# Rework of the seven-product FFN down projection: early weight loads, new PSUM bank assignment, and closing additions carried into the next group

A Trainium2 kernel in Tile, reviewed for correctness before it was run.

## The reference

~~~python
import jax
import jax.numpy as jnp
from jax import lax
import numpy as np
D_MODEL = 1024
BATCH = 1
SEQ = 512
DEPTH = 2
N_A_LAYERS = DEPTH // 2
N_B_LAYERS = DEPTH - N_A_LAYERS
HEAD_DIM = 64
MIX_WIDTH = D_MODEL
MEM_HEADS = 4
MEM_WIDTH = MEM_HEADS * HEAD_DIM
MAIN_WIDTH = MIX_WIDTH - MEM_WIDTH
CHUNK = 128
A_GROUPS = 6
A_GROUP_DIM = MAIN_WIDTH // A_GROUPS
FOX_HEADS = MAIN_WIDTH // HEAD_DIM
Q_BLOCK = 128
N_MEM = 256
D_FF = -(-8 * D_MODEL // (3 * 256)) * 256
RMS_EPS = 1e-6
LN_EPS = 1e-5
FORGET_BIAS = 4.0
kernel_name = "yoco_gmlp_fox_memory_hybrid"
def rmsnorm(x, g):
    xf = x.astype(jnp.float32)
    y = xf * lax.rsqrt(jnp.mean(xf * xf, axis=-1, keepdims=True) + RMS_EPS)
    return (y * g.astype(jnp.float32)).astype(x.dtype)
def layernorm(x, g, b):
    xf = x.astype(jnp.float32)
    mu = jnp.mean(xf, axis=-1, keepdims=True)
    xc = xf - mu
    y = xc * lax.rsqrt(jnp.mean(xc * xc, axis=-1, keepdims=True) + LN_EPS)
    return (y * g.astype(jnp.float32) + b.astype(jnp.float32)).astype(x.dtype)
def memory_attention(q_mem, mem_n, w_mem_kv):
    B, S, _ = q_mem.shape
    M = mem_n.shape[1]
    k, v = jnp.split(mem_n @ w_mem_kv, 2, axis=-1)
    q = q_mem.reshape(B, S, MEM_HEADS, HEAD_DIM)
    k = k.reshape(B, M, MEM_HEADS, HEAD_DIM)
    v = v.reshape(B, M, MEM_HEADS, HEAD_DIM)
    logits = jnp.einsum('bshd,bmhd->bhsm', q, k).astype(jnp.float32) * (HEAD_DIM ** -0.5)
    p = jax.nn.softmax(logits, axis=-1).astype(v.dtype)
    o = jnp.einsum('bhsm,bmhd->bshd', p, v)
    return o.reshape(B, S, MEM_WIDTH)
def chunked_spatial_gating(u, v, w_s, b_s, ln_g, ln_b):
    B, S, _ = u.shape
    u = jax.nn.gelu(u)
    v = layernorm(jax.nn.gelu(v), ln_g, ln_b)
    nc = S // CHUNK
    vc = v.reshape(B, nc, CHUNK, A_GROUPS, A_GROUP_DIM)
    mask = jnp.tril(jnp.ones((CHUNK, CHUNK), dtype=bool))
    w = jnp.where(mask[None], w_s, jnp.zeros((), w_s.dtype))
    s = jnp.einsum('gts,bcsgd->bctgd', w, vc) + b_s.T[None, None, :, :, None]
    return u * s.reshape(B, S, MAIN_WIDTH)
def forgetting_attention(q, k, v, log_f):
    B, S, H, Dh = q.shape
    c = jnp.cumsum(log_f, axis=1)
    cT = c.transpose(0, 2, 1)
    nb = S // Q_BLOCK
    qb = q.reshape(B, nb, Q_BLOCK, H, Dh).transpose(1, 0, 2, 3, 4)
    cb = cT.reshape(B, H, nb, Q_BLOCK).transpose(2, 0, 1, 3)
    kpos = jnp.arange(S)
    scale = Dh ** -0.5
    def block(args):
        i, qi, ci = args
        qpos = i * Q_BLOCK + jnp.arange(Q_BLOCK)
        logits = jnp.einsum('bthd,bshd->bhts', qi, k).astype(jnp.float32) * scale
        logits = logits + ci[..., :, None] - cT[..., None, :]
        mask = kpos[None, :] <= qpos[:, None]
        logits = jnp.where(mask, logits, -jnp.inf)
        p = jax.nn.softmax(logits, axis=-1).astype(v.dtype)
        return jnp.einsum('bhts,bshd->bthd', p, v)
    o = lax.map(block, (jnp.arange(nb), qb, cb))
    return o.transpose(1, 0, 2, 3, 4).reshape(B, S, H * Dh)
def setup_inputs(seed: int = 0) -> dict:
    key = jax.random.key(seed)
    ks = jax.random.split(key, 24)
    f32 = jnp.float32
    def dense(k, shape, fan_in):
        return jax.random.normal(k, shape, f32) * (fan_in ** -0.5)
    def gain(k, shape):
        return 1.0 + 0.05 * jax.random.normal(k, shape, f32)
    x = jax.random.normal(ks[0], (BATCH, SEQ, D_MODEL), f32)
    mem = jax.random.normal(ks[1], (BATCH, N_MEM, D_MODEL), f32)
    w_shared_kv = jnp.concatenate([
        dense(ks[19], (D_MODEL, 2 * MAIN_WIDTH), D_MODEL),
        0.1 * dense(ks[20], (D_MODEL, FOX_HEADS), D_MODEL)], axis=-1)
    return {
        'x': x,
        'mem': mem,
        'ln_mix_pre': gain(ks[2], (DEPTH, D_MODEL)),
        'ln_mix_post': gain(ks[3], (DEPTH, D_MODEL)),
        'ln_ffn_pre': gain(ks[4], (DEPTH, D_MODEL)),
        'ln_ffn_post': gain(ks[5], (DEPTH, D_MODEL)),
        'ln_mem': gain(ks[6], (DEPTH, D_MODEL)),
        'w_mem_kv': dense(ks[7], (DEPTH, D_MODEL, 2 * MEM_WIDTH), D_MODEL),
        'w_out': dense(ks[8], (DEPTH, MIX_WIDTH, D_MODEL), MIX_WIDTH),
        'w_ffn_gate': dense(ks[9], (DEPTH, D_MODEL, D_FF), D_MODEL),
        'w_ffn_up': dense(ks[10], (DEPTH, D_MODEL, D_FF), D_MODEL),
        'w_ffn_down': dense(ks[11], (DEPTH, D_FF, D_MODEL), D_FF),
        'w_in_a': dense(ks[12], (N_A_LAYERS, D_MODEL, 2 * MAIN_WIDTH + MEM_WIDTH), D_MODEL),
        'w_spatial': dense(ks[13], (N_A_LAYERS, A_GROUPS, CHUNK, CHUNK), CHUNK),
        'b_spatial': 1.0 + 0.05 * jax.random.normal(ks[14], (N_A_LAYERS, A_GROUPS, CHUNK), f32),
        'ln_v_g': gain(ks[15], (N_A_LAYERS, MAIN_WIDTH)),
        'ln_v_b': 0.02 * jax.random.normal(ks[16], (N_A_LAYERS, MAIN_WIDTH), f32),
        'ln_shared': gain(ks[17], (D_MODEL,)),
        'w_shared_kv': w_shared_kv,
        'b_forget': FORGET_BIAS + 0.1 * jax.random.normal(ks[18], (FOX_HEADS,), f32),
        'w_in_b': dense(ks[21], (N_B_LAYERS, D_MODEL, MAIN_WIDTH + MEM_WIDTH), D_MODEL),
    }
def reference(x, mem, ln_mix_pre, ln_mix_post, ln_ffn_pre, ln_ffn_post, ln_mem,
              w_mem_kv, w_out, w_ffn_gate, w_ffn_up, w_ffn_down, w_in_a,
              w_spatial, b_spatial, ln_v_g, ln_v_b, ln_shared, w_shared_kv,
              b_forget, w_in_b):
    B, S, _ = x.shape
    h = x
    k_s = v_s = log_f_s = None
    for layer in range(DEPTH):
        a = rmsnorm(h, ln_mix_pre[layer])
        mem_n = rmsnorm(mem, ln_mem[layer])
        if layer < N_A_LAYERS:
            proj = a @ w_in_a[layer]
            u = proj[..., :MAIN_WIDTH]
            v = proj[..., MAIN_WIDTH:2 * MAIN_WIDTH]
            q_mem = proj[..., 2 * MAIN_WIDTH:]
            main = chunked_spatial_gating(u, v, w_spatial[layer], b_spatial[layer],
                                          ln_v_g[layer], ln_v_b[layer])
        else:
            if layer == N_A_LAYERS:
                s_in = rmsnorm(h, ln_shared)
                kvf = s_in @ w_shared_kv
                k_s = kvf[..., :MAIN_WIDTH].reshape(B, S, FOX_HEADS, HEAD_DIM)
                v_s = kvf[..., MAIN_WIDTH:2 * MAIN_WIDTH].reshape(B, S, FOX_HEADS, HEAD_DIM)
                log_f_s = jax.nn.log_sigmoid(kvf[..., 2 * MAIN_WIDTH:].astype(jnp.float32)
                                             + b_forget.astype(jnp.float32))
            proj = a @ w_in_b[layer - N_A_LAYERS]
            q = proj[..., :MAIN_WIDTH].reshape(B, S, FOX_HEADS, HEAD_DIM)
            q_mem = proj[..., MAIN_WIDTH:]
            main = forgetting_attention(q, k_s, v_s, log_f_s)
        mixed = jnp.concatenate([main, memory_attention(q_mem, mem_n, w_mem_kv[layer])], axis=-1)
        h = h + rmsnorm(mixed @ w_out[layer], ln_mix_post[layer])
        f = rmsnorm(h, ln_ffn_pre[layer])
        f = (jax.nn.silu(f @ w_ffn_gate[layer]) * (f @ w_ffn_up[layer])) @ w_ffn_down[layer]
        h = h + rmsnorm(f, ln_ffn_post[layer])
    return h
_drawn_inputs = setup_inputs
def setup_inputs(seed=0):
    import zlib
    import numpy as np
    out = dict(_drawn_inputs(seed))
    spreads = {}
    factors = {'ln_mem': 5.18,
     'ln_v_b': 5.969,
     'b_forget': 28.472,
     'b_spatial': 2.788,
     'ln_v_g': 4.021,
     'ln_shared': 8.0}
    for name, (base, spread) in spreads.items():
        noise = np.random.default_rng([zlib.crc32(name.encode()), seed]).standard_normal(out[name].shape)
        drawn = base * np.exp(spread * noise) if base else spread * noise
        out[name] = jnp.asarray(drawn.astype(out[name].dtype))
    for name, factor in factors.items():
        out[name] = (out[name] * factor).astype(out[name].dtype)
    return out
~~~

## The kernel before

This version passed the check below.

Parts that the change does not touch are left out, as marked.

~~~python
from contextlib import ExitStack, contextmanager
import concourse.bass as bass
import concourse.tile as tile
from concourse import mybir
from concourse._compat import with_exitstack
F32 = mybir.dt.float32
F32R = mybir.dt.float32r
BF16 = mybir.dt.bfloat16
AF = mybir.ActivationFunctionType
ALU = mybir.AluOpType
AX = mybir.AxisListType
PSUM = bass.MemoryType.PSUM
P = 128
T = 512
D = 1024
KT = 8
TB = T // P
NMEM = 256
MAIN = 768
NG = 6
HID = 22
HEADS = 12
MH = 4
RMS_EPS = 1e-6
LN_EPS = 1e-5
NEG = -1.0e30
G_MIX_PRE, G_MIX_POST, G_FFN_PRE, G_FFN_POST, G_MEM, G_SHARED = 0, 2, 4, 6, 8, 10
HALVES = ((0, 256), (256, 512))
FULL = (0, 512)
ORDER = (6, 7, 0, 1, 2, 3, 4, 5)
@with_exitstack
def hybrid(ctx: ExitStack, tc: tile.TileContext, i: dict, out: bass.AP):
    nc = tc.nc
    cp = ctx.enter_context(tc.tile_pool(name="const", bufs=1))
    ap = ctx.enter_context(tc.tile_pool(name="acts", bufs=36))
    yp = ctx.enter_context(tc.tile_pool(name="plain", bufs=12))
    tp = ctx.enter_context(tc.tile_pool(name="temps", bufs=4))
    wp = ctx.enter_context(tc.tile_pool(name="weights", bufs=4))
    sp = ctx.enter_context(tc.tile_pool(name="small", bufs=8))
    dp = ctx.enter_context(tc.tile_pool(name="rows", bufs=1, space=bass.MemoryType.DRAM))
    pp = ctx.enter_context(tc.tile_pool(name="psum", bufs=3, space=PSUM))
# ... lines 42 to 46 left out
    def act(s, dt=F32R, shape=(P, T)):
        return ap.tile(list(shape), dt, tag="a", name=name(s))
    def plain(s, shape=(P, T), dt=F32):
        return yp.tile(list(shape), dt, tag="y", name=name(s))
    def prob(s, shape=(P, T)):
        return tp.tile(list(shape), F32, tag="p", name=name(s), bufs=6)
    def temp(s, shape=(P, T), tag="t", bufs=4, dt=F32):
        return tp.tile(list(shape), dt, tag=tag, name=name(s), bufs=bufs)
    def small(s, n=4, dt=F32):
        return sp.tile([P, n], dt, tag=f"s{n}", name=name(s))
    def ps(tag, shape=(P, T), s="ps"):
        return pp.tile(list(shape), F32, tag=tag, name=name(s), bufs=2 if tag == "tr" else 3)
    V, A, PE, G = nc.vector, nc.scalar, nc.tensor, nc.gpsimd
# ... lines 60 to 74 left out
    gains = cp.tile([P, 11 * 8 + 8], F32, name="gains")
# ... lines 76 to 79 left out
    ident = cp.tile([P, P], F32, name="ident")
# ... lines 81 to 84 left out
    tri = cp.tile([P, T], F32R, name="tri")
# ... lines 86 to 91 left out
    neg = cp.tile([P, T], BF16, name="neg")
    V.tensor_copy(neg, neg_f)
    avg = cp.tile([P, 1], F32, name="avg")
    V.memset(avg, 1.0 / D)
    mhalf = cp.tile([P, 4], F32, name="mhalf")
    V.memset(mhalf, -0.5)
    rms_eps = cp.tile([P, 1], F32, name="rms_eps")
    V.memset(rms_eps, RMS_EPS)
    early = cp.tile([P, 1], F32, name="early")
    A.activation(early, avg, AF.Copy, scale=2.0)
    def pair_of_parts(n=512, aside=False):
        if aside:
            return act("whi"), act("wlo")
        return (wp.tile([P, max(n, 512)], F32R, tag="hi", name=name("whi"), bufs=8)[:, :n],
                wp.tile([P, max(n, 512)], F32R, tag="lo", name=name("wlo"), bufs=8)[:, :n])
    def cut(pair, w):
        return [(pair[0][:, d : d + w], pair[1][:, d : d + w]) for d in range(0, pair[0].shape[1], w)]
    def loaded(src):
        raw = wp.tile([P, 1024], F32, tag="raw", name=name("raw"), bufs=4)
        last_load[0] = nc.sync.dma_start(raw, src)
        return raw
    def prepared(src, shape, aside=False):
        raw = wp.tile([P, 1024], F32, tag="raw", name=name("raw"), bufs=4)
# ... lines 115 to 117 left out
        return weight_parts(raw, shape, aside)
    def weight_parts(raw, shape, aside=False):
        n = shape[0] * shape[1]
        parts = []
# ... lines 122 to 126 left out
    def moving_pair(src, aside=False):
        raw = wp.tile([P, 1024], F32, tag="raw", name=name("raw"), bufs=4)
# ... lines 129 to 135 left out
        return parts
    def out_weights(layer, kp, dh, aside=False):
        return moving_pair(i["w_out"][layer, 4 * dh : 4 * dh + 4, :, 256 * kp : 256 * kp + 256]
                           .rearrange("m p c -> p m c"), aside)
    def down_weights(layer, k, dh, aside=False):
        return moving_pair(i["w_down"][layer, 4 * dh : 4 * dh + 4, :, k : k + 2, :]
                           .rearrange("m p k c -> p m (k c)"), aside)
    def token_products(o, x, w, tb, start, stop):
        c = slice(tb * P, (tb + 1) * P)
        return mm3(o.rearrange("p (m c) -> p m c", c=P), (x[0][:, c], x[1][:, c]), w, start, stop)
    def mm3(o, w, x, start, stop, more=False):
        PE.matmul(o, w[0], x[0], start=start, stop=False, skip_group_check=more)
        PE.matmul(o, w[0], x[1], start=False, stop=False, skip_group_check=more)
        return PE.matmul(o, w[1], x[0], start=False, stop=stop, skip_group_check=more)
    def group(ws, xs, cols, tags, nk=KT, what="ps", after={}, lag=0):
        c0, c1 = cols
        outs = [ps(t, (P, c1 - c0), s=what) for t in tags]
# ... lines 153 to 176 left out
    def later(src_dst):
        with tc.issue_after(last_load[0].ins):
            for dst, src in src_dst:
                nc.sync.dma_start(dst, src)
    def split(src, hi, lo, eng=None):
        last_parts[:] = A.copy(hi, src), (eng or V).tensor_sub(lo, src, hi)
    def scaled_parts(src, g, hi, lo):
        last_parts[:] = (A.activation(hi, src, AF.Copy, scale=g),
                         V.scalar_tensor_tensor(out=lo, in0=src, scalar=g, in1=hi, op0=ALU.mult, op1=ALU.subtract))
    @contextmanager
    def behind(some):
        with ExitStack() as s:
            for ins in some:
# ... lines 190 to 196 left out
    class Norm:
        def __init__(self, width=T):
            self.r4 = small("r4")
            self.acc, self.width = None, width
        def add(self, src):
            if self.acc is None:
                self.acc = temp("acc", tag="acc", bufs=2)
                A.activation(self.acc, src, AF.Square)
            else:
                sq = temp("sq")
                A.activation(sq, src, AF.Square)
                V.tensor_add(self.acc, self.acc, sq)
        def finish(self, cols, bank="tr"):
            c0, c1 = cols
            tbs = range(c0 // P, c1 // P)
# ... lines 212 to 218 left out
            with tc.high_priority():
                V.tensor_scalar_add(v[:, t0:t1], st[:, t0:t1], RMS_EPS)
                rsqrt(self.r4[:, t0:t1], v[:, t0:t1], t1 - t0)
        def sums(self, tb, cols):
            return [self.acc[:, c + tb * P : c + (tb + 1) * P] for c in range(0, T, self.width)]
        def spread(self, cols, dst=None):
# ... lines 225 to 230 left out
    class PairNorm(Norm):
        def __init__(self):
            self.r4 = small("r4")
            self.sq = {}
        def pair(self, j, cols):
# ... lines 236 to 241 left out
            if j == KT // 2 - 1:
                V.tensor_add(t[:, 0, :], t[:, 0, :], t[:, 1, :])
        def sums(self, tb, cols):
            return [self.sq[0, cols][:, 0, tb * P - cols[0] : (tb + 1) * P - cols[0]]]
    h = cp.tile([P, KT, T], F32, name="h")
    rbc = cp.tile([P, T], F32, name="rbc")
# ... lines 248 to 253 left out
    rmem = cp.tile([P, NMEM], F32, name="rmem")
    r4m = cp.tile([P, 2], F32, name="r4m")
# ... lines 256 to 267 left out
    def stacked(f, cols, q, eng=None):
        c0, c1 = cols
        for j in range(2):
            own, other = rows(j)
            A.copy(q[j][own, c0:c1], f[own, c0:c1])
            (eng or V).tensor_sub(q[j][other, c0:c1], f[own, c0:c1], q[j][own, c0:c1])
    def mem_key_weights(layer):
        return [prepared(i["w_mem_k"][layer, m], (KT, P)) for m in range(2)]
    def mem_inputs(layer, memt):
        xs = []
        for k in range(KT):
# ... lines 279 to 281 left out
        return xs
    def mem_project(layer, xs, wk):
        keys = []
        wv = [prepared(i["w_mem_v"][layer, kh], (4, 256)) for kh in range(2)]
# ... lines 286 to 327 left out
    class Softmax:
        by_scalar = ()
        def __init__(self):
            self.nmx, self.sm = small("nmx"), small("sm")
            self.p, self.tr = {}, {}
        def weigh(self, tb, lg, p, mask=None):
            c = slice(tb, tb + 1)
            if mask is None:
# ... lines 336 to 360 left out
    class MemHead(Softmax):
        def __init__(self, layer, pr, j, q, dst):
            super().__init__()
            self.kv, self.pr, self.j, self.q, self.dst = mem_kv[layer], pr, j, q[pr], dst
# ... lines 365 to 384 left out
    class FoxHead(Softmax):
        TURNS = ((0,), (1, 3), (2,))
        by_scalar = (3,)
        def __init__(self, pr, j, vals, dst):
            super().__init__()
            self.pr, self.j, self.vals, self.dst = pr, j, vals, dst
# ... lines 391 to 419 left out
    def attend(heads, before={}, between={}):
# ... lines 421 to 444 left out
        for f in late:
            f()
    def mem_heads(layer, q, mixed):
        heads = [MemHead(layer, pr, j, q, mixed) for pr in range(2) for j in range(2)]
        return heads
    gained, gain_row = {}, [None]
    def row_of_gains(block):
        gain_row[0] = dp.tile([KT, P], F32, name="row")
# ... lines 453 to 456 left out
    def spread_gains():
        row = gain_row[0]
        gain_row[0] = wp.tile([P, D], F32, tag="raw", name=name("raw"), bufs=4)
        nc.sync.dma_start(gain_row[0], row.rearrange("a b -> (a b)").partition_broadcast(P))
    def layer_a():
# ... lines 462 to 464 left out
        wq, raws = ([], []), [wp.tile([P, 1024], F32, tag="raw", name=name("raw"), bufs=4) for _ in range(2)]
        def query_weights(m, c0, c1):
            last_load[0] = nc.sync.dma_start(raws[m][:, c0:c1], i["w_a_q"][m][:, c0:c1])
            for c in range(c0, c1, 512):
                pair = pair_of_parts()
                split(raws[m][:, c : c + 512], *pair)
                wq[m].extend(cut(pair, P))
        def tokens(k0, k1):
            nc.sync.dma_start(h[:, k0:k1, :], i["x"][:, k0:k1, :])
            for k in range(k0, k1):
# ... lines 475 to 506 left out
        with tc.tile_pool(name="sgu", bufs=1) as lp:
            bsp = lp.tile([P, NG, P], F32, name="bsp")
# ... lines 509 to 565 left out
            vrows = lp.tile([2 * NG, P], F32, name="vrows")
            vcols = lp.tile([P, 2 * NG], F32, name="vcols")
# ... lines 568 to 570 left out
            wsf = wp.tile([P, 1024], F32, tag="raw", name="wsf", bufs=4)
# ... lines 572 to 576 left out
            mv = lp.tile([P, TB, 2], F32, name="mv")
# ... lines 578 to 585 left out
            def stats():
                for tk in range(TB):
                    st = sp.tile([P, 3, 6], F32, tag="bn", name=name("bn"))
# ... lines 589 to 622 left out
            for n in range(3):
                both = wp.tile([P, 536], F32R, tag=("hi", "lo")[n % 2], name=name("ws"), bufs=8)[:, :512].rearrange(
# ... lines 625 to 656 left out
        return mix_tail(0, mixed, ys)
    def tail_of(xs, load, ys, eps=None, last=False):
        ws = {}
        nk = len(xs)
# ... lines 661 to 716 left out
        return tail, ys
    def turned(ys, k, tbs, out):
        for n, tb in enumerate(tbs):
            row_turned(ys[tb], k, out[:, n * P : (n + 1) * P])
    def row_turned(y, k, out):
        PE.transpose(out, y[k // 4][:, k % 4 * P : (k % 4 + 1) * P], ident)
    def residual(o, k, cols, post):
        c0, c1 = cols
        V.scalar_tensor_tensor(out=h[:, k, c0:c1], in0=o, scalar=gain(post, k), in1=h[:, k, c0:c1],
                               op0=ALU.mult, op1=ALU.add)
    def out_part(layer, mixed):
        ys = [[None] * 2 for _ in range(TB)]
        def block(dh):
            w, o = [], []
            def load():
# ... lines 732 to 742 left out
        return ys, [block(dh) for dh in range(2)]
    def mix_tail(layer, mixed, ys):
        return tail_of([mixed[k] for k in ORDER[4:]], lambda kp, dh, aside: out_weights(layer, 2 + kp, dh, aside), ys)
    def boundary(phase, post, pre, nnorm, dst, block, evac, scaled=None):
        tail, ys = phase
        h0, h1 = HALVES
        xs = {} if scaled is not None else [None] * KT
        def turn(half, pairs):
            cols = HALVES[half]
            c0, c1 = cols
# ... lines 753 to 786 left out
        def give(done):
            nnorm.spread(h0, dst)
            evac(done, h0)
        outs = group(ws[:2], inputs(1), h0, ["mm", "lg"], after={1: lambda done=outs: give(done)})
        nnorm.finish(h1)
        outs += group(ws[2:], inputs(1), h0, ["mm", "lg"])
        def close():
            nnorm.spread(h1, dst)
            evac(outs, h1)
        return xs, close
    def pair_parts(s, src, room=None):
        hi, lo = room or [act(f"{s}{n}", shape=(P, 2, 256)) for n in ("hi", "lo")]
        split(src, hi, lo)
        return hi, lo
    def combined(xs, scaled, xp):
        t3, d2, t4 = [], [], []
        for j in range(2):
            b11, b12, b21, b22 = (scaled[x] for x in ((j, 0), (j, 1), (j + 2, 0), (j + 2, 1)))
            V.tensor_sub(b11, b11, b12)
            V.tensor_sub(b12, b22, b12)
            t3.append(pair_parts("t3", b12))
            V.scalar_tensor_tensor(out=b22, in0=b11, scalar=-1.0, in1=b22, op0=ALU.mult, op1=ALU.subtract)
            d2.append(pair_parts("d2", b22))
            V.scalar_tensor_tensor(out=b21, in0=b22, scalar=-1.0, in1=b21, op0=ALU.mult, op1=ALU.subtract)
            t4.append(pair_parts("t4", b21, [xp.tile([P, 2, 256], F32R, tag="t4", name=name("t4")) for _ in range(2)]))
        def end():
            for j in range(2):
                split(scaled[j, 0], *xs[j, 1])
        halves = lambda pairs: [tuple(t[:, x, :] for t in p) for p in pairs for x in range(2)]
        quadrant = lambda j, half: halves([xs[j, half], xs[j + 1, half]])
        return (quadrant(0, 0), halves(t3), quadrant(2, 0), halves(d2), halves(t4), quadrant(2, 1), quadrant(0, 1)), end
    class Seven:
        def __init__(self, xs, src, rows):
            self.xs, self.rows = xs, rows
            w1, w2 = loaded(src(0)), loaded(src(1))
            self.a = [w[:, d : d + 512] for w in (w1, w2) for d in (0, 512)]
            self.x, self.p, self.q = ps("mm", s="x"), ps("lg", (P, 256), s="a"), ps("tr", (P, 256), s="e")
            self.s1, self.s2 = prob("s1"), prob("s2")
        def parts(self, src):
            pair = pair_of_parts()
            split(src, *pair)
            return pair
        def sums(self):
            a11, a12, a21, a22 = self.a
            self.s3 = temp("s3")
            V.tensor_add(self.s3, a11, a21)
            self.w1 = self.parts(a11)
            V.tensor_add(a21, a21, a22)
            self.w2 = self.parts(a12)
            V.tensor_add(a11, a21, a11)
            V.tensor_add(a12, a11, a12)
        def product(self, o, w, n, more=False):
            for k, w in enumerate(cut(w, P)):
                mm3(o, w, self.xs[n][k], k == 0 and not more, k == KT // 2 - 1, more)
        ORDER = (1, 7, 6, 2, 5, 4, 3)
        def carry(self, dst, src):
            with tc.high_priority():
                A.copy(dst, src)
        def run(self, what):
            a11, a12, a21, a22 = self.a
            left, right = (slice(*c) for c in HALVES)
            if what == 1:
                self.product(self.p, self.w1, 0)
                self.carry(self.x[:, left], self.p)
            elif what == 2:
                self.product(self.x[:, left], self.w2, 2, True)
            elif what == 3:
                self.product(self.x[:, right], self.parts(a12), 5, True)
            elif what == 4:
                self.product(self.q, self.parts(a22), 4, True)
            elif what == 5:
                self.product(self.p, self.parts(a21), 6, True)
                self.carry(self.x[:, right], self.p)
            elif what == 6:
                self.product(self.p, self.parts(a11), 3, True)
                self.carry(self.q, self.p)
            else:
                self.product(self.q, self.parts(self.s3), 1)
                self.carry(self.s1[:, left], self.q)
        def end(self):
            left, right = (slice(*c) for c in HALVES)
            s1, s2 = self.s1, self.s2
            V.tensor_add(s2[:, left], self.q, s1[:, left])
# ... lines 870 to 872 left out
    class FirstSeven(Seven):
        def run(self, what):
            a11, a12, a21, a22 = self.a
            left, right = (slice(*c) for c in HALVES)
            s1, s2 = self.s1, self.s2
            if what == 1:
                self.product(self.p, self.w1, 0)
                A.copy(s1[:, left], self.p)
            elif what == 2:
                self.product(self.x[:, left], self.w2, 2)
            elif what == 3:
                self.product(self.x[:, right], self.parts(a12), 5, True)
            elif what == 4:
                self.product(self.q, self.parts(a22), 4, True)
            elif what == 5:
                self.product(self.p, self.parts(a21), 6, True)
                A.copy(s1[:, right], self.p)
            elif what == 6:
                self.product(self.p, self.parts(a11), 3, True)
                A.copy(s2[:, left], self.p)
            else:
                self.product(self.q, self.parts(self.s3), 1)
                A.copy(s2[:, right], self.q)
        def end(self):
            left, right = (slice(*c) for c in HALVES)
            s1, s2 = self.s1, self.s2
            V.tensor_add(s2[:, left], self.q, s2[:, left])
            V.tensor_add(s2[:, right], self.p, s2[:, right])
            self.rows(1, s2, s2)
            ended[0] = V.tensor_add(s1, self.x, s1)
            self.rows(0, s1, s1)
    ended = [None]
    def sevens(pair, plain_first, opens=False):
        if not plain_first:
            for make in pair:
                u = make()
                with behind(ended if opens else ()):
                    u.sums()
                opens = False
                for n in u.ORDER:
                    u.run(n)
                u.end()
            return
        us = []
        for make in pair:
            us.append(make())
            us[-1].sums()
            for n in (1, 2, 3):
                us[-1].run(n)
        for some in ((7, 6), (4, 5)):
            for u in us:
                for n in some:
                    u.run(n)
        for u in us:
            u.end()
    def feed_forward(layer, phase, xp, meanwhile=None):
        nnorm = PairNorm()
        rb = rbc
        groups = ((2, 6), (6, 10), (10, 14), (14, 18), (18, 22))
        def hidden(gate, up, f, cols):
            c0, c1 = cols
            n = c1 - c0
            gr = temp("gr")
# ... lines 936 to 939 left out
            V.tensor_mul(ff[:, :n], up, s[:, :n])
            split(ff[:, :n], f[0][:, c0:c1], f[1][:, c0:c1])
        gates = [None] * 3
        def gate_rows(row, src, g):
            end = V.tensor_mul(g, src, rb)
            gates[2] = A.activation(g, g, AF.Silu, scale=-1.0 if row else 1.0)
            gates[row] = g
            return end
        def up_rows(row, src, u, fs, done):
            if row:
                end = V.scalar_tensor_tensor(out=u, in0=src, scalar=-1.0, in1=gates[1], op0=ALU.mult, op1=ALU.mult)
            else:
                end = V.tensor_mul(u, src, gates[0])
            if done:
                done(row, u)
            else:
                split(u, *fs[len(fs) - 2 + row])
            return end
        def split_aside(src, hi, lo, aside):
            if not aside:
                return split(src, hi, lo)
            A.copy(hi, src)
            A.activation(lo, hi, AF.Copy, scale=-1.0)
            G.dma_start(lo, src, accum_op=ALU.add)
        class Inner:
            def __init__(self, k, aside):
                self.k, self.aside, self.u = k, aside, {}
            def __call__(self, row, u):
                self.u[row] = u
                if len(self.u) == 2:
                    self.combine(self.u[0], self.u[1])
            def combine(self, u0, u1):
                left, right = (slice(*c) for c in HALVES)
                first = tp.tile([P, 2, 256], F32R, tag="acc", name=name("b11"), bufs=2)
                split(u0[:, left], first[:, 0, :], first[:, 1, :])
                second, both, other = [(act("fhi"), act("flo")) for _ in range(3)]
                split(u1, *second)
                V.tensor_sub(u0[:, left], u0[:, right], u0[:, left])
                V.tensor_sub(u0[:, right], u1[:, right], u0[:, right])
                V.tensor_sub(u1[:, right], u0[:, left], u1[:, right])
                V.tensor_add(u1[:, left], u1[:, right], u1[:, left])
                split_aside(u0, *both, self.aside)
                split_aside(u1, *other, self.aside)
                half = lambda pair, c: tuple(t[:, c] for t in pair)
                self.x = {1: (first[:, 0, :], first[:, 1, :]), 2: half(second, left), 3: half(second, right),
                          4: half(other, left), 5: half(both, left), 6: half(other, right), 7: half(both, right)}
        class DownSeven:
            def __init__(self, pair, spare):
                self.x = pair.x
                if spare:
                    a11, a12, a21, a22 = (plain("wd").rearrange("p (m c) -> p m c", m=4) for _ in range(4))
                    for n, a in enumerate((a11, a12, a21, a22)):
                        last_load[0] = nc.sync.dma_start(
                            a, i["w_down"][layer, 4 * (n // 2) : 4 * (n // 2) + 4, :, pair.k + n % 2, :].rearrange("m p c -> p m c"))
                else:
                    raws = []
                    for dh in range(2):
                        raw = wp.tile([P, 1024], F32, tag="raw", name=name("raw"), bufs=4)
                        last_load[0] = nc.sync.dma_start(
                            raw.rearrange("p (m c) -> p m c", m=4),
                            i["w_down"][layer, 4 * dh : 4 * dh + 4, :, pair.k : pair.k + 2, :].rearrange("m p k c -> p m (k c)"))
                        raws.append(raw.rearrange("p (m k c) -> p m k c", m=4, k=2))
                    a11, a12, a21, a22 = (r[:, :, x, :] for r in raws for x in range(2))
                self.w = {4: a22}
                s3 = temp("s3").rearrange("p (m c) -> p m c", m=4)
                V.tensor_sub(s3, a11, a21)
                self.w[1] = self.parts(a11)
                V.tensor_add(a21, a21, a22)
                self.w[2] = self.parts(a12)
                V.tensor_sub(a11, a11, a21)
                V.tensor_add(a12, a11, a12)
                self.w.update({3: a12, 5: a21, 6: a11, 7: s3})
            def parts(self, src):
                pair = pair_of_parts()
                split(src, *(t.rearrange("p (m c) -> p m c", m=4) for t in pair))
                return pair
            def product(self, outs, n, start, stop):
                w = self.w[n]
                if n > 2:
                    w = self.parts(w)
                for x, o in enumerate(outs):
                    c = slice(x * P, (x + 1) * P)
                    mm3(o, tuple(t[:, c] for t in self.x[n]), w, start, stop, True)
        def down_sevens(pairs):
            def put(x, *where):
                some = prob("yo")
                A.copy(some, x)
                for tb, dh in where:
                    G.dma_start(ys[tb][dh], some, accum_op=ALU.add)
            def final(x, tb, dh):
                V.tensor_add(ys[tb][dh], x, ys[tb][dh])
            a, b = DownSeven(pairs[0], False), None
            chain = [ps("lg", s="yc") for _ in range(2)]
            a.product(chain, 1, True, False)
            lows = [ps("mm", s="yl") for _ in range(2)]
            a.product(lows, 2, True, False)
            shared = [ps(t, s="ys") for t in ("tr", "tr")]
            a.product(shared, 7, True, False)
            ups = [ps(t, s="yu") for t in ("mm", "lg")]
            a.product(ups, 3, True, False)
            b = DownSeven(pairs[1], True)
            b.product(chain, 1, False, True)
            for x in range(2):
                put(chain[x], (x, 0))
            b.product(shared, 7, False, True)
            for x in range(2):
                put(shared[x], (x, 1), (x + 2, 1))
            for u in (a, b):
                u.product(chain, 6, False, u is b)
            for x in range(2):
                A.copy(shared[x], chain[x])
            b.product(ups, 3, False, True)
            for x in range(2):
                final(ups[x], x + 2, 0)
            a.product(chain, 5, False, False)
            a.product(shared, 4, False, False)
            b.product(lows, 2, False, True)
            for x in range(2):
                final(lows[x], x, 0)
            b.product(chain, 5, False, True)
            for x in range(2):
                put(chain[x], (x + 2, 0), (x + 2, 1))
            b.product(shared, 4, False, True)
            for x in range(2):
                final(shared[x], x, 1)
        fs = [(act("fhi"), act("flo")) for _ in range(2)]
        def first(n, aside):
            return prepared(i["w_up" if n % 2 else "w_gate"][layer, n // 2], (KT, P), aside)
        def evac_first(outs, cols):
            for m in range(2):
                hidden(outs[2 * m], outs[2 * m + 1], fs[m], cols)
        scaled = {}
        a, close = boundary(phase, G_MIX_POST + layer, G_FFN_PRE + layer, nnorm, rb, first, evac_first, scaled)
        w = [down_weights(layer, 0, dh) for dh in range(2)]
        close()
        xs, last = combined(a, scaled, xp)
        last()
        ys = [[plain("y") for _ in range(2)] for _ in range(TB)]
        for tb in range(TB):
            for dh in range(2):
                o = ps("lg" if dh else "mm", s="y")
                for k in range(2):
                    token_products(o, fs[k], w[dh][k], tb, k == 0, k == 1)
                A.copy(ys[tb][dh], o)
        for gi, (k0, k1) in enumerate(groups):
            fs, pairs = [], []
            for m in range(k0, k1, 2):
                if meanwhile and m == k1 - 2 and gi == len(groups) - 1:
                    next(meanwhile)
                if gi < len(groups) - 1:
                    pairs.append(Inner(m, m < k1 - 2))
                else:
                    fs += [(act("fhi"), act("flo")) for _ in range(2)]
                Kind = FirstSeven if m == 2 else Seven
                sevens((lambda: Kind(xs, lambda n: i["w_gate"][layer, m + n], gate_rows),
                        lambda: Kind(xs, lambda n: i["w_up"][layer, m + n],
                                     lambda row, src, t: up_rows(row, src, t, fs, pairs and pairs[-1]))), m == 2, m == k0)
            nk = k1 - k0
            if gi == len(groups) - 1:
                if layer:
                    with behind([gates[2]]):
                        A.preload_act_table_set("natural_log_exp_and_others")
                if meanwhile:
                    next(meanwhile)
                eps = small("eps")
                V.tensor_mul(eps, nnorm.r4, nnorm.r4)
                V.reciprocal(eps, eps)
                V.tensor_scalar_mul(eps, eps, RMS_EPS)
                return tail_of(fs, lambda kp, dh, aside, k0=k0: down_weights(layer, k0 + 2 * kp, dh, aside), ys, eps,
                               layer == 1)
            down_sevens(pairs)
    def layer_b(phase, fp):
        bnorm = PairNorm()
        r4b = bnorm.r4
        qm = [(act("q"), act("q")) for _ in range(2)]
        qs = [plain("q") for _ in range(6)]
        def queries(m, o, cols):
            c0, c1 = cols
            f = qs[m] if m < 6 else temp("q")
            V.scalar_tensor_tensor(out=f[:, c0:c1], in0=o, scalar=0.125, in1=rbc[:, c0:c1],
                                   op0=ALU.mult, op1=ALU.mult)
            if m >= 6:
                stacked(f, cols, qm[m - 6])
        first = (6, 7, 0, 1)
        def evac_first(outs, cols):
            for m, o in zip(first, outs):
                queries(m, o, cols)
        a, close = boundary(phase, G_FFN_POST, G_MIX_PRE + 1, bnorm, rbc,
                            lambda n, aside: prepared(i["w_b_q"][first[n]], (KT, P), aside), evac_first)
        for m in range(2, 6):
            [o] = group([prepared(i["w_b_q"][m], (KT, P))], a, FULL, ["mm" if m % 2 else "lg"])
            if m == 2:
                close()
                with behind(last_parts):
                    A.preload_act_table_set("natural_log_exp_and_others")
            queries(m, o, FULL)
        mixed = [None] * KT
        split_vals = [fp.tile([P, TB, 2, 2, 64], F32R, name=f"vals{n}") for n in range(2)]
# ... lines 1138 to 1141 left out
        def key_block(m):
# ... lines 1143 to 1145 left out
            def piece(n):
                if n == 0:
                    o.append(ps("mm", s="k"))
                for k in range(2 * n, 2 * n + 2):
                    mm3(o[0], w[k], s_act[k], k == 0, k == KT - 1)
                if n == 3:
                    keys.append(act("k", F32))
                    V.tensor_mul(keys[m], o[0], rbc)
            return load, [lambda n=n: piece(n) for n in range(4)]
        def fsmall(s, dt=F32):
            return sp.tile([P, TB, HEADS], dt, tag="fs", name=name(s), bufs=10)
        wf = wp.tile([P, KT, HEADS], F32, tag="wf", name="wf", bufs=1)
        bf = cp.tile([P, HEADS], F32, name="bf")
        later([(wf, i["w_f"]), (bf, i["b_f"].partition_broadcast(P))])
        z, sums = fsmall("z"), {}
        def value_block(j):
            w, o = [], []
            width = 256 + (0 if j else HEADS)
            def load():
                for kh in range(2):
# ... lines 1166 to 1169 left out
                    for x in range(0, 4, 2):
                        pair = [t.rearrange("p (a b) -> p a b", a=2) for t in pair_of_parts(2 * width)]
                        k = 4 * kh + x
                        split(raw[:, x : x + 2, :], *(t[:, :, :256] for t in pair))
                        split(wf[:, k : k + 2, :], *(t[:, :, 256:] for t in pair))
                        w.extend(tuple(t[:, y, :] for t in pair) for y in range(2))
            def piece(tk, kh):
                if kh == 0:
                    o.append(ps("mm", (P, width), s="v"))
                c = slice(tk * P, (tk + 1) * P)
                for k in range(4 * kh, 4 * kh + 4):
                    mm3(o[tk], (s_act[k][0][:, c], s_act[k][1][:, c]), w[k], k == 0, k == KT - 1)
                if kh:
                    if tk % 2 == 0:
                        vals[j, tk // 2] = plain("vf", (P, 2, 256))
                    A.activation(vals[j, tk // 2][:, tk % 2, :], o[tk][:, :256], AF.Copy, scale=r4b[:, tk : tk + 1])
                    if j == 0:
                        V.scalar_tensor_tensor(out=z[:, tk, :], in0=o[tk][:, 256:], scalar=r4b[:, tk : tk + 1], in1=bf,
                                               op0=ALU.mult, op1=ALU.add)
            return load, [lambda tk=tk, kh=kh: piece(tk, kh) for tk in range(TB) for kh in range(2)]
        fill = queue([value_block(0), key_block(0), key_block(1), value_block(1), key_block(2), key_block(3),
                      value_block(2), key_block(4), key_block(5)])
        def forget():
# ... lines 1193 to 1196 left out
            A.activation(l1, w1, AF.Ln)
            V.scalar_tensor_tensor(out=c1_, in0=w1, scalar=-1.0, in1=e, op0=ALU.add, op1=ALU.subtract)
            V.reciprocal(w1, w1)
            V.tensor_mul(c1_, c1_, w1)
            V.tensor_sub(l1, l1, c1_)
            lf = fsmall("lf")
            V.scalar_tensor_tensor(out=lf, in0=z, scalar=0.0, in1=l1, op0=ALU.min, op1=ALU.subtract)
            sums["parts"] = fsmall("lfh", F32R), fsmall("lfl", F32R)
            split(lf, *sums["parts"])
        def cumulate():
            cs = ps("mm", s="cs")
            lfh, lfl = sums["parts"]
            for tb in range(TB):
                n = T - tb * P
                for part in (lfh, lfl):
                    PE.matmul(cs[:HEADS, tb * P :], part[:, tb, :], tri[:, :n],
                              start=(tb == 0 and part is lfh), stop=(tb == TB - 1 and part is lfl))
            cc = sums["cc"] = tp.tile([P, T], F32R, tag="acc", name="cc", bufs=2)
            ch, cl, nh, nl = (cc[32 * n : 32 * n + HEADS, :] for n in range(4))
            A.copy(ch, cs[:HEADS, :])
            V.tensor_sub(cl, cs[:HEADS, :], ch)
            A.activation(nh, ch, AF.Copy, scale=-1.0)
# ... lines 1219 to 1223 left out
        def pair_split(pr):
            pair["q"], pair["k"] = pair_of_parts(), pair_of_parts()
            split(qs[pr], *pair["q"])
            split(keys[pr], *pair["k"])
        def head_parts(u, n):
# ... lines 1229 to 1266 left out
    with tc.tile_pool(name="ffn0", bufs=4) as xp:
        phase = feed_forward(0, phase, xp, memory())
    with tc.tile_pool(name="fox", bufs=1) as fp:
        phase = layer_b(phase, fp)
    with tc.tile_pool(name="ffn1", bufs=4) as xp:
# ... lines 1272 to 1309 left out
def kernel(**inputs):
# ... lines 1311 to 1346 left out
    aps = {n[3:]: nc.dram_tensor(n, a.shape, mybir.dt.from_np(a.dtype), kind="ExternalInput").ap()
           for n, a in arrays.items()}
    out = nc.dram_tensor("out", (P, KT, T), F32, kind="ExternalOutput").ap()
# ... lines 1350 to 1355 left out
~~~

## The change

The change rearranges the down projection of each four-block FFN group so the tensor engine waits less. The second pair's weights are fetched before that pair's gate and up products. Both pairs' products 6, 5, 4 and 3 are interleaved per output, and P3 now accumulates on the same PSUM chain that already holds P1+P6+P5, so no separate banks are needed for it. The last PSUM-to-SBUF additions are returned as `rest` and run inside the next group's first gate unit, so the next group's matmuls can start before them.

~~~diff
--- before.py
+++ after.py
@@ -901,17 +901,20 @@
             self.rows(1, s2, s2)
             ended[0] = V.tensor_add(s1, self.x, s1)
             self.rows(0, s1, s1)
     ended = [None]
-    def sevens(pair, plain_first, opens=False):
+    def sevens(pair, plain_first, opens=False, rest=None):
         if not plain_first:
             for make in pair:
                 u = make()
                 with behind(ended if opens else ()):
                     u.sums()
                 opens = False
                 for n in u.ORDER:
                     u.run(n)
+                    if rest and n == 2:
+                        rest()
+                        rest = None
                 u.end()
             return
         us = []
         for make in pair:
@@ -961,10 +964,10 @@
             A.copy(hi, src)
             A.activation(lo, hi, AF.Copy, scale=-1.0)
             G.dma_start(lo, src, accum_op=ALU.add)
         class Inner:
-            def __init__(self, k, aside):
-                self.k, self.aside, self.u = k, aside, {}
+            def __init__(self, aside):
+                self.aside, self.u = aside, {}
             def __call__(self, row, u):
                 self.u[row] = u
                 if len(self.u) == 2:
                     self.combine(self.u[0], self.u[1])
@@ -983,86 +986,96 @@
                 half = lambda pair, c: tuple(t[:, c] for t in pair)
                 self.x = {1: (first[:, 0, :], first[:, 1, :]), 2: half(second, left), 3: half(second, right),
                           4: half(other, left), 5: half(both, left), 6: half(other, right), 7: half(both, right)}
         class DownSeven:
-            def __init__(self, pair, spare):
-                self.x = pair.x
+            def __init__(self, k, spare):
                 if spare:
-                    a11, a12, a21, a22 = (plain("wd").rearrange("p (m c) -> p m c", m=4) for _ in range(4))
-                    for n, a in enumerate((a11, a12, a21, a22)):
+                    self.a = [plain("wd").rearrange("p (m c) -> p m c", m=4) for _ in range(4)]
+                    for n, a in enumerate(self.a):
                         last_load[0] = nc.sync.dma_start(
-                            a, i["w_down"][layer, 4 * (n // 2) : 4 * (n // 2) + 4, :, pair.k + n % 2, :].rearrange("m p c -> p m c"))
+                            a, i["w_down"][layer, 4 * (n // 2) : 4 * (n // 2) + 4, :, k + n % 2, :].rearrange("m p c -> p m c"))
                 else:
                     raws = []
                     for dh in range(2):
                         raw = wp.tile([P, 1024], F32, tag="raw", name=name("raw"), bufs=4)
                         last_load[0] = nc.sync.dma_start(
                             raw.rearrange("p (m c) -> p m c", m=4),
-                            i["w_down"][layer, 4 * dh : 4 * dh + 4, :, pair.k : pair.k + 2, :].rearrange("m p k c -> p m (k c)"))
+                            i["w_down"][layer, 4 * dh : 4 * dh + 4, :, k : k + 2, :].rearrange("m p k c -> p m (k c)"))
                         raws.append(raw.rearrange("p (m k c) -> p m k c", m=4, k=2))
-                    a11, a12, a21, a22 = (r[:, :, x, :] for r in raws for x in range(2))
-                self.w = {4: a22}
+                    self.a = [r[:, :, x, :] for r in raws for x in range(2)]
+            def sums(self, pair):
+                self.x = pair.x
+                a11, a12, a21, a22 = self.a
+                self.w = {2: a12, 4: a22}
                 s3 = temp("s3").rearrange("p (m c) -> p m c", m=4)
                 V.tensor_sub(s3, a11, a21)
                 self.w[1] = self.parts(a11)
                 V.tensor_add(a21, a21, a22)
-                self.w[2] = self.parts(a12)
                 V.tensor_sub(a11, a11, a21)
-                V.tensor_add(a12, a11, a12)
-                self.w.update({3: a12, 5: a21, 6: a11, 7: s3})
-            def parts(self, src):
+                self.w.update({5: a21, 6: a11, 7: s3})
+            def parts(self, src, aside=False):
                 pair = pair_of_parts()
-                split(src, *(t.rearrange("p (m c) -> p m c", m=4) for t in pair))
+                split_aside(src, *(t.rearrange("p (m c) -> p m c", m=4) for t in pair), aside)
                 return pair
+            def weights(self, n):
+                w = self.w[n]
+                if n == 2:
+                    w = self.parts(w)
+                    V.tensor_add(self.a[1], self.a[0], self.a[1])
+                    self.w[3] = self.a[1]
+                elif n != 1:
+                    w = self.parts(w)
+                return w
             def product(self, outs, n, start, stop):
-                w = self.w[n]
-                if n > 2:
-                    w = self.parts(w)
+                w = self.weights(n)
                 for x, o in enumerate(outs):
-                    c = slice(x * P, (x + 1) * P)
-                    mm3(o, tuple(t[:, c] for t in self.x[n]), w, start, stop, True)
-        def down_sevens(pairs):
-            def put(x, *where):
+                    self.one(o, x, n, w, start, stop)
+            def one(self, o, x, n, w, start, stop):
+                c = slice(x * P, (x + 1) * P)
+                mm3(o, tuple(t[:, c] for t in self.x[n]), w, start, stop, True)
+        def down_sevens(us, pairs):
+            def put(x, to):
                 some = prob("yo")
                 A.copy(some, x)
-                for tb, dh in where:
-                    G.dma_start(ys[tb][dh], some, accum_op=ALU.add)
-            def final(x, tb, dh):
-                V.tensor_add(ys[tb][dh], x, ys[tb][dh])
-            a, b = DownSeven(pairs[0], False), None
-            chain = [ps("lg", s="yc") for _ in range(2)]
+                G.dma_start(ys[to[0]][to[1]], some, accum_op=ALU.add)
+                return some
+            def both(outs, n):
+                ws = [u.weights(n) for u in us]
+                for x, o in enumerate(outs):
+                    for u, w in zip(us, ws):
+                        u.one(o, x, n, w, False, u is b)
+            a, b = us
+            a.sums(pairs[0])
+            chain, shared, lows = ([ps(t, s=n) for _ in range(2)] for t, n in (("mm", "yc"), ("lg", "ys"), ("tr", "yl")))
             a.product(chain, 1, True, False)
-            lows = [ps("mm", s="yl") for _ in range(2)]
+            a.product(shared, 7, True, False)
             a.product(lows, 2, True, False)
-            shared = [ps(t, s="ys") for t in ("tr", "tr")]
-            a.product(shared, 7, True, False)
-            ups = [ps(t, s="yu") for t in ("mm", "lg")]
-            a.product(ups, 3, True, False)
-            b = DownSeven(pairs[1], True)
+            b.sums(pairs[1])
             b.product(chain, 1, False, True)
             for x in range(2):
                 put(chain[x], (x, 0))
             b.product(shared, 7, False, True)
+            both_sums = [put(shared[x], (x, 1)) for x in range(2)]
             for x in range(2):
-                put(shared[x], (x, 1), (x + 2, 1))
-            for u in (a, b):
-                u.product(chain, 6, False, u is b)
+                G.dma_start(ys[x + 2][1], both_sums[x], accum_op=ALU.add)
+            both(chain, 6)
+            with tc.high_priority():
+                for x in range(2):
+                    A.copy(shared[x], chain[x])
+            b.product(lows, 2, False, True)
+            both(chain, 5)
             for x in range(2):
-                A.copy(shared[x], chain[x])
-            b.product(ups, 3, False, True)
+                put(chain[x], (x + 2, 1))
             for x in range(2):
-                final(ups[x], x + 2, 0)
-            a.product(chain, 5, False, False)
-            a.product(shared, 4, False, False)
-            b.product(lows, 2, False, True)
-            for x in range(2):
-                final(lows[x], x, 0)
-            b.product(chain, 5, False, True)
-            for x in range(2):
-                put(chain[x], (x + 2, 0), (x + 2, 1))
-            b.product(shared, 4, False, True)
-            for x in range(2):
-                final(shared[x], x, 1)
+                V.tensor_add(ys[x][0], lows[x], ys[x][0])
+            both(shared, 4)
+            both(chain, 3)
+            def rest():
+                for x in range(2):
+                    V.tensor_add(ys[x + 2][0], chain[x], ys[x + 2][0])
+                for x in range(2):
+                    V.tensor_add(ys[x][1], shared[x], ys[x][1])
+            return rest
         fs = [(act("fhi"), act("flo")) for _ in range(2)]
         def first(n, aside):
             return prepared(i["w_up" if n % 2 else "w_gate"][layer, n // 2], (KT, P), aside)
         def evac_first(outs, cols):
@@ -1080,21 +1093,24 @@
                 o = ps("lg" if dh else "mm", s="y")
                 for k in range(2):
                     token_products(o, fs[k], w[dh][k], tb, k == 0, k == 1)
                 A.copy(ys[tb][dh], o)
+        rest = None
         for gi, (k0, k1) in enumerate(groups):
-            fs, pairs = [], []
+            fs, pairs, downs = [], [], []
             for m in range(k0, k1, 2):
                 if meanwhile and m == k1 - 2 and gi == len(groups) - 1:
                     next(meanwhile)
                 if gi < len(groups) - 1:
-                    pairs.append(Inner(m, m < k1 - 2))
+                    pairs.append(Inner(m < k1 - 2))
+                    if m > k0:
+                        downs.append(DownSeven(m, True))
                 else:
                     fs += [(act("fhi"), act("flo")) for _ in range(2)]
                 Kind = FirstSeven if m == 2 else Seven
                 sevens((lambda: Kind(xs, lambda n: i["w_gate"][layer, m + n], gate_rows),
                         lambda: Kind(xs, lambda n: i["w_up"][layer, m + n],
-                                     lambda row, src, t: up_rows(row, src, t, fs, pairs and pairs[-1]))), m == 2, m == k0)
+                                     lambda row, src, t: up_rows(row, src, t, fs, pairs and pairs[-1]))), m == 2, m == k0, m == k0 and rest)
             nk = k1 - k0
             if gi == len(groups) - 1:
                 if layer:
                     with behind([gates[2]]):
@@ -1106,9 +1122,9 @@
                 V.reciprocal(eps, eps)
                 V.tensor_scalar_mul(eps, eps, RMS_EPS)
                 return tail_of(fs, lambda kp, dh, aside, k0=k0: down_weights(layer, k0 + 2 * kp, dh, aside), ys, eps,
                                layer == 1)
-            down_sevens(pairs)
+            rest = down_sevens([DownSeven(k0, False)] + downs, pairs)
     def layer_b(phase, fp):
         bnorm = PairNorm()
         r4b = bnorm.r4
         qm = [(act("q"), act("q")) for _ in range(2)]
~~~

## The check

The check is the build for the chip, then a run in the instruction-level simulator with its race detector on. The run must end, and the outputs must be finite and agree with the reference within bounds. The ways it can end:

A. it passes
B. a data race: two accesses to the same memory (SBUF, PSUM or DRAM) that nothing orders, a PSUM bank conflict among them
C. a semaphore race: a wait that different increments can meet, or an increment or clear that is not ordered with a wait and can change what the wait sees
D. deadlock or hang: instructions wait on each other for ever, whether the build finds the cycle, the simulator stops, or the run times out
E. NaN or inf turns up in an output or on the way
F. wrong values: finite, but they differ from the reference by more than the check allows
G. a read of memory that was never written or still holds another tile's data, or an access out of bounds
H. the build refuses the kernel: no space, an operand or instruction that the hardware rules do not allow, or a check of the builder such as low-precision accumulation
I. the chip stops the program with an error

## The review, before the run

**Algebra.** The old code produced four results:
- ys[x][0] += P1+P2
- ys[x][1] += P7+(P1+P6)+P4
- ys[x+2][0] += P3+(P1+P6+P5)
- ys[x+2][1] += P7+(P1+P6+P5)

In the new code `chain` is P1 when put to (x,0), and `both(chain, 6)` makes it P1+P6, which is copied into `shared`. `both(chain, 5)` adds P5, and that sum is put to (x+2,1). `both(chain, 3)` adds P3 and `rest` adds the chain to ys[x+2][0]. `shared` is P7, sent to (x,1) and (x+2,1), then P1+P6+P4, which `rest` adds to ys[x][1]. `lows` is P2. All four outputs match.

**Weight updates in place.** `sums` leaves a[0] = a11−a21−a22. `weights(2)` splits a12 first and only then runs `V.tensor_add(self.a[1], self.a[0], self.a[1])`. Product 2 precedes product 3 for both units, and a[0] is not changed again. `weights(1)` returns the pair already split in `sums`. `split_aside` is always called here with `aside` False.

**PSUM slots.** There are 3 mm, 3 lg and 2 tr banks. `down_sevens` holds 2 mm, 2 lg and 2 tr. When `rest` is deferred, two mm and two lg stay held. The next gate unit needs one mm, one lg and one tr. The third mm and lg slots are free, and `lows` is drained before `rest` is returned. `rest` runs after n == 2 of that gate unit, before the up unit asks for its fourth mm and lg tile. There is no slot cycle.

**Every `rest` is consumed.** Group 0 has none and takes the `plain_first` path. Groups 1 to 4 pass it at m == k0, the returning last group included. It runs before `tail_of` reads ys and before `next(meanwhile)` at m == k1−2.

**Written bits.** `chain`, `shared` and `lows` each begin with start=True over 512 columns, so later start=False products accumulate. `A.copy(shared[x], chain[x])` lands where P7 left the bits set; the skill's PSUM page says ScalarE writes do not change them.

The delicate user is `Seven.x`, which is seeded by `carry` and never gets a start. It needs all 512 columns already marked in whichever mm bank it receives. Formerly `lows` and `ups` refreshed all three mm banks in each group; now `chain` refreshes two and the gate's x takes the third. That bank's marks come from the initial ys loop, which has four full-width mm tiles over three slots, or from an earlier x. `Seven` never clears them, and its 256-column starts fall only on lg and tr. This place deserves the least trust, because it depends on slot rotation covering the third bank.

**SBUF slots.**
- y: 8 ys plus 4 wd equals 12. The previous wd tiles are last read by `weights(3)`, before the next group's `DownSeven(m, True)`.
- a: each group's two `Inner` objects still use 12, and `rest` touches none of them.
- p: six `yo` tiles per group, as before. `both_sums` feeds two DMAs each and waits on nothing later.
- raw: two for `DownSeven(k0, False)`, created at the same point as before.
- hi/lo: `both` holds two pairs at once out of 8.

**Ordering on ys.** The accumulating DMAs and vector additions all go through tracked tiles. (x+2,1) receives two DMAs, as before. The `rest` writes precede the next group's puts in program order. The high-priority copy still depends on the reads of `shared` by `put` and on the chain matmuls.

**Queues.** Early wd loads on SP may wait for the previous down part. That part needs only loads already issued, so no cycle forms.

**Indices and operands.** wd uses `k + n % 2` with k = m, and `pairs[1]` matches `downs[0]`. `b` is bound before `both` is called. Each vector addition has one PSUM input.

**Chances.** A 86%, B 2%, C 1%, D 4%, E 1%, F 4%, G 1%, H 1%, I 0%.

Forecast: A.

## The result

The version passed the check. It also gave the right result on a Trainium2 chip.

## Why

The version passed the check and was right on the chip, so the rearranged sums are correct as run. No variant of the changed lines was run; every slip below is marked as not run.

**Chains that change meaning.** `chain` holds P1 when it is put to (x, 0). It holds P1+P6 when copied into `shared`, P1+P6+P5 when put to (x+2, 1), and that plus P3 when `rest` reads it. Each reader comes before the next accumulation in code, and Tile tracks the tile's reads and writes. `A.copy(shared[x], chain[x])` therefore reads before `both(chain, 5)` writes, even under `tc.high_priority()`. Moving `both(chain, 3)` ahead of the put would have sent P3 to ys[x+2][1] (not run).

**Seeds in PSUM.** After the copy, `both(shared, 4)` must add to data that ScalarE wrote. The Trainium skill's page "PSUM — Partial Sum Buffer" says ScalarE writes leave the written bits alone, and a matmul without the start flag adds where the bit is set. `a.product(shared, 7, True, False)` had marked all 512 columns. A start flag on product 4 would have discarded the copied P1+P6 (not run).

`Seven.x` relies on the same rule without ever starting its own bank. `chain` now refreshes two mm banks per group and leaves the third as earlier users left it. In `feed_forward`, the users printed here mark whole rows from the first `ys` loop on: that loop writes 512 columns, `FirstSeven` fills the left half with product 2 and the right half with product 3, and later `x` tiles clear nothing. The results agree with this, but the slot chosen for each tile is not shown, and neither are the PSUM tiles that `next(meanwhile)` may take in the last group.

**Weights updated in place.** In `weights(2)`, `w = self.parts(w)` comes before `V.tensor_add(self.a[1], self.a[0], self.a[1])`. Product 2 thus sees a12 and product 3 sees a11−a21−a22+a12. Both units run product 2 on `lows` before `both(chain, 3)`. Swapping the two lines would have given product 2 the wrong weights (not run).

**The deferred additions.** `rest` from groups 0 to 3 goes to groups 1 to 4 through `m == k0 and rest`. Only group 0 takes the `plain_first` path, which ignores the argument, and there it is None. Group 4 returns through `tail_of`, and its `rest` runs in its first gate unit, well before that. Had the last group not received it, ys[x+2][0] and ys[x][1] would have lacked the closing terms of group 3 (not run).

**Slots.** While `rest` is pending, two of three mm and two of three lg banks are held. The gate unit takes the third of each. `lows` has left tr, because its additions stand before `both(shared, 4)`. In SBUF, eight `ys` and four `wd` tiles fill the twelve `y` slots. The next group's `wd` loads wait for the previous group's last reads of its `wd` tiles, which stand earlier in code and need only loads already issued. A second spare unit per group, held at the same time, would have needed sixteen slots (not run).

**Accumulating DMAs.** ys[x+2][1] is the target of two accumulating DMAs per group, and ys[x][1] of one followed by a vector addition. All go through tracked tiles, and the race detector stayed quiet.

**Not settled.** The run does not separate these reasons from one another. It does not show which physical bank each `x` received, and the left-out lines of `Seven.end` were not checked here.

## On a chip

A simulator pass leaves open whether real PSUM bits, which persist from earlier use, support the ScalarE-seeded sums, and whether accumulating DMAs into one `ys` tile really stay apart in time; the first point rests on the Trainium skill's page "PSUM — Partial Sum Buffer", the second on its page "DMA: Bandwidth & Descriptors". The reported chip run was right, which answers both for that run only.

## The review in hindsight

The forecast of A was right. Two steps decided it. The first wrote out the contents of `chain` at each read and matched all four output formulas. The second followed `rest` through every group, including the last one that returns.

The review was also right to treat `Seven.x` as the weakest place, since the change takes away a refresh of the third mm bank that the old `ups` tiles had given.

One step is true but gives a reason that its conclusion does not need. It says `rest` runs "before the up unit asks for its fourth mm and lg tile" and uses this to rule out a slot cycle. The gate unit's own `x` and `p` are finished at `u.end()`, before the up unit is made. Two held chain banks plus the up unit's tile would still make three. The position after n == 2 frees banks sooner, but the count does not need it. The count does bind at the next call of `down_sevens`, which wants two more mm and two more lg banks.

## What to carry to other kernels

When the last reads of accumulators are deferred into a later stage, list the banks still held, add what that stage takes first, and check that every path, the returning last trip included, runs the deferred part exactly once. When a sum gains new terms on one PSUM chain, write down its contents at each read. When tiles move between PSUM tags, look for accumulations seeded by ScalarE or VectorE that never start their own bank, and find who marks every column of it and who may have cleared those marks since.
